# A change to a kernel

A Trainium2 kernel in raw Bass. Each change is traced through the code before it is run; then its result is given, and at the end why.

## The inputs

From the reference program:

~~~python
D_MODEL = 1024
BATCH = 1
SEQ = 256
DEPTH = 2
HEAD_DIM = 64
N_A_LAYERS = DEPTH // 2
N_B_LAYERS = DEPTH - N_A_LAYERS
DIFF_HEADS = D_MODEL // (2 * HEAD_DIM)
DIL_GROUPS = ((128, 1), (512, 4), (2048, 16))
N_GROUPS = len(DIL_GROUPS)
DIL_HEADS = D_MODEL // HEAD_DIM
D_FF = 4 * D_MODEL
ROPE_THETA = 10000.0
BLOCK = 128
LAM_STD = 0.1
EPS = 1e-6
MEM_LEN = 256
CONV_WIDTH = 256
CONV_K = 3
RET_HEADS = 4
RET_QK_DIM = 64
RET_V_DIM = 128
RET_CHUNK = 128
RET_QK = RET_HEADS * RET_QK_DIM
RET_V = RET_HEADS * RET_V_DIM
ROPE_BASE = 10000.0
SG_GROUPS = 4
SG_GROUP_DIM = 64
SG_WIDTH = SG_GROUPS * SG_GROUP_DIM
SG_CHUNK = 128
N_BRANCH = 3
XA_HEADS = 4
XA_HEAD_DIM = D_MODEL // XA_HEADS
D_FF_2 = -(-8 * D_MODEL // (3 * 256)) * 256
IN_WIDTHS = (CONV_WIDTH, CONV_WIDTH, CONV_WIDTH,
             RET_QK, RET_QK, RET_V, RET_V,
             2 * SG_WIDTH,
             N_BRANCH * D_MODEL)
IN_COLS = int(sum(IN_WIDTHS))
_drawn_inputs = setup_inputs
def setup_inputs(seed=0):
    out = dict(first_inputs(seed))
    for name, value in second_inputs(seed + 1).items():
        if name != "x":
            out[name + "_2"] = value
    return out
def setup_inputs(seed=0):
    import zlib
    import numpy as np
    out = dict(_drawn_inputs(seed))
    spreads = {}
    factors = {'a_k_gain': 3.268,
     'a_lam_q1': 8.0,
     'a_sub_gain': 2.84,
     'kv_norm': 8.0,
     'kv_k_gain': 8.0,
     'b_norm': 8.0,
     'b_q_gain': 8.0,
     'norm_mix_2': 3.604,
     'ret_gn_2': 8.0,
     'sg_ln_2': 8.0,
     'norm_xa_2': 8.0,
     'norm_mem_2': 8.0,
     'norm_ffn_2': 5.353,
     'final_norm_2': 2.854}
    for name, (base, spread) in spreads.items():
        noise = np.random.default_rng([zlib.crc32(name.encode()), seed]).standard_normal(out[name].shape)
        drawn = base * np.exp(spread * noise) if base else spread * noise
        out[name] = __import__('jax').numpy.asarray(drawn.astype(out[name].dtype))
    for name, factor in factors.items():
        out[name] = (out[name] * factor).astype(out[name].dtype)
    return out
~~~

## The kernel

This version passes the check below. Parts that the changes do not touch are left out, as marked.

~~~python
import math
from contextlib import ExitStack
import numpy as np
import concourse.bass as bass
from concourse import mybir
from concourse.alu_op_type import AluOpType as ALU
ACT = mybir.ActivationFunctionType
F32, F32R, BF16, I32 = mybir.dt.float32, mybir.dt.float32r, mybir.dt.bfloat16, mybir.dt.int32
X = mybir.AxisListType.X
P = 128
EPS = 1e-6
RAW, SPLIT = 3, 3
# ... lines 13 to 26 left out
    def mark(self, name, key=None, by=1):
        s = self.sem(name)
        self.count[name] += by
        if key is not None:
            assert key not in self.seen, key
            self.seen[key] = (name, self.count[name])
        return s, by
    def at(self, *key):
        if self.known is None:
            self.asked.add(key)
            return self.sem("unknown"), 1
        name, value = self.known[key]
        return self.sem(name), value
# ... lines 40 to 59 left out
def build(nc, a, a_c, out, known):
    S, D = a["x"].shape[1:]
    T = S // P
    KD = D // P
# ... lines 64 to 68 left out
    with ctx:
        M = Marks(nc, ctx, known)
        mark, at = M.mark, M.at
# ... lines 72 to 78 left out
        hT = [(sb(f"hT{i}_hi", [P, KD, S], F32R), sb(f"hT{i}_lo", [P, KD, S], F32R)) for i in range(2)]
        wide = sb("wide", [P, 2 * 3072])
        ident = sb("ident", [P, P])
# ... lines 82 to 105 left out
        ps = ctx.enter_context(nc.psum_tensor("ps", [P, 8, 512], F32))
        ACC, TB, SC, OB = 0, 2, 4, 6
# ... lines 108 to 209 left out
        mst, dst = take(T, 16), take(T, 16)
# ... lines 211 to 246 left out
        def gcol(name, k):
            return gT[:, grow[name] + k:grow[name] + k + 1]
# ... lines 249 to 254 left out
        def settle(eng, ins, name, *key):
            ins.then_inc(*mark(name, key))
            eng.wait_ge(*at(*key))
        def x_ready(v, t, n):
            return ("xload", n) if v == 0 else ("x", v, t, n)
        VMIX = [4 + 3 * l for l in range(L2)]
        XGAIN = {0: "a_norm", 1: "m0", 2: "b", 3: "m1"}
        for l in range(L2):
            XGAIN.update({VMIX[l]: f"mix{l}", VMIX[l] + 1: f"xa{l}", VMIX[l] + 2: f"ffn{l}"})
# ... lines 264 to 273 left out
        B_TURNS = {9: (0, 0, 0), 13: (0, 0, 1), 21: (0, 1, 0), 25: (0, 1, 1), 33: (0, 2, 0), 37: (0, 2, 1),
# ... lines 275 to 283 left out
        def by_position(ap):
            return ap.rearrange("p (r a) -> p a r", r=4)
        def by_token(ap):
            return ap.rearrange("p (a r) -> p a r", r=4)
        @block.sync
        def _(sp):
            for dst_ap, src, key in ((grows[0:N1, 0, :], a["rows"][0:N1], None), (grows[0:N2, 1, :], a["rows"][N1:N1 + N2], None),
                                     (ident[:], a_c["c_ident"], ("constants",))):
                sp.dma_start(dst_ap, src).then_inc(*mark("constants_loaded", key, 16))
            for m, (kc, cols, srcs) in enumerate(tiles):
                slot = m % RAW
                if m >= RAW:
                    sp.wait_ge(*at("lo", m - RAW))
# ... lines 297 to 309 left out
                if m == 1:
                    for dst_ap, src, key in (
                            (cs[:], a_c["c_cs"], None), (csp, a_c["c_cs_split"], None), (heads_in, a["heads"].partition_broadcast(P), None),
                            (wide[:, 0:384 + 2 * 512], a_c["c_mask"], ("constants 2",))):
                        sp.dma_start(dst_ap, src).then_inc(*mark("constants2_loaded", key, 16))
# ... lines 315 to 327 left out
        def _(pe):
            c = Walk()
            def transposes(srcs):
                u = c.tu
                if u >= 2:
                    pe.wait_ge(*at("T free", u - 2))
                for j, s in enumerate(srcs):
                    n = s.shape[0]
# ... lines 336 to 341 stand in the diff
            def turn(src, nk, ready):
                for g in range(nk // 2):
                    for key in ready(g):
                        pe.wait_ge(*at(*key))
                    transposes([src[:, t, k * P:(k + 1) * P] for k in (2 * g, 2 * g + 1) for t in range(T)])
            def tile(h, k0, banks, start, stop, turned=None, free=None, mid=None, early=None):
                m = c.m
                kc, cols, _ = tiles[m]
                hi, lo = h
                pe.wait_ge(*(at("lo", m) if m else at("lo half")))
                n = min(512, cols)
                for half in range(cols // n):
                    for t in range(T):
                        if free is not None:
                            pe.wait_ge(*at(*free(t, half)))
                        for k in range(kc):
                            if turned is not None and t == half == 0 and k % 2 == 0:
                                pe.wait_ge(*at("T free", turned + (k0 + k) // 2))
                            if m == 0 and t == 0 and k == 2:
                                pe.wait_ge(*at("lo", 0))
                            w = k * cols + half * n
                            acc = ps[:, banks[t][half], 0:n]
                            wh, wl = whi[:, m % SPLIT, w:w + n], wlo[:, m % SPLIT, w:w + n]
                            xh, xl = hi[:, k0 + k, t * P:(t + 1) * P], lo[:, k0 + k, t * P:(t + 1) * P]
                            pe.matmul(acc, xh, wh, start=start and k == 0, stop=False)
                            pe.matmul(acc, xh, wl, start=False, stop=False)
                            ins = pe.matmul(acc, xl, wh, start=False, stop=stop and k == kc - 1)
                            if k == kc - 1:
                                ins.then_inc(*mark("products", ("acc", m, t, half)))
                            if early is not None and t == half == 0 and k == kc - 1:
                                early()
                            if mid is not None and (half, t, k) == ((0, T - 1, kc // 2 - 1) if cols == n else (1, 0, kc - 1)):
                                mid()
                c.m += 1
            def chunk(h, turned=None, k0=0, k1=KD, hooks=(None, None), early=None, late=None):
                ch = c.ch
                free = (lambda t, half: ("acc free", ch - 1, t)) if ch else None
                for mid, first in zip(hooks, (early, late)):
                    if k0 < k1:
                        kc = tiles[c.m][0]
                        tile(h, k0, ACCB, k0 == 0, k0 + kc == KD, turned, free if k0 == 0 else None, mid, first)
                        k0 += kc
                if k0 == KD:
# ... lines 385 to 398 stand in the diff
                    transposes([qk_raw[s][:, t, k * P:(k + 1) * P] for k in (2 * g, 2 * g + 1) for t in range(T)])
                return c.tu
            def scores(i, p):
                if p:
                    pe.wait_ge(*at("exp", i, p - 1))
                elif i:
# ... lines 405 to 407 left out
                for t in range(T):
                    a0, b0 = SEGS[t]
                    for h in range(2):
                        r = slice(64 * h, 64 * h + 64)
# ... lines 412 to 420 left out
            def av(i, p):
# ... lines 422 to 427 left out
                col = slice(p * P, (p + 1) * P)
# ... lines 429 to 464 left out
            def b_scores(half, i):
# ... lines 466 to 469 left out
                elif half:
# ... lines 471 to 477 left out
                mine = slice(t * P, (t + 1) * P)
                for g, keys, col in ((0, slice(0, S), slice(0, S)), (1, mine, slice(S, S + P)), (2, mine, slice(S + P, S + 2 * P))):
# ... lines 480 to 509 left out
            def b_hook(hook):
                half, step, p, turned = b_steps(hook)
# ... lines 512 to 523 left out
            def split_scales():
# ... lines 525 to 527 left out
                pick = ident[:].rearrange("p (a r) -> p r a", r=4)
# ... lines 529 to 535 left out
            def up_chunk(turned=None, early=None, slot=None, n=0, mid=None):
                ch = c.ch
                hi, lo = hT[0]
                for k0 in (0, 4):
                    m = c.m
                    pe.wait_ge(*at("lo", m))
                    for nb in range(4):
                        if k0 == 0 and nb % 2 == 0:
                            pe.wait_ge(*at("acc free", ch - 1, nb // 2))
                        for k in range(4):
                            if turned is not None and nb == 0 and k % 2 == 0:
                                pe.wait_ge(*at("T free", turned + (k0 + k) // 2))
                            w = k * 512 + nb * P
                            acc = ps[:, ACC + nb // 2, (nb % 2) * S:(nb % 2 + 1) * S]
                            wh, wl = whi[:, m % SPLIT, w:w + P], wlo[:, m % SPLIT, w:w + P]
                            xh, xl = hi[:, k0 + k, :], lo[:, k0 + k, :]
                            pe.matmul(acc, wh, xh, start=k0 == k == nb % 2 == 0, stop=False)
                            pe.matmul(acc, wh, xl, start=False, stop=False)
                            ins = pe.matmul(acc, wl, xh, start=False, stop=k0 == 4 and k == 3 and nb % 2 == 1)
                        if nb % 2:
                            ins.then_inc(*mark("products", ("acc", m, nb // 2, 0)))
                        if early is not None and k0 == 0 and nb == 1:
                            early()
                        if mid is not None and nb == 1:
                            mid(n + k0 // 4)
                    c.m += 1
                    if k0 == 4:
                        c.ch += 1
                    if slot is not None:
                        slot(n + k0 // 4)
            def mlp(v):
                G = FF // 512
                up_chunk(tx[v], lambda: x_half(v, 1))
                for j in range(1, G + 1):
                    if j < G:
                        up_chunk()
                    for i in range(2):
                        last = j == G and i == 1
                        pe.wait_ge(*at("up lo", v, j - 1, i))
# ... lines 575 to 585 left out
            for n in range(A_UNITS):
                ch = c.ch
                free = (lambda t, half: ("acc free", ch - 1, t)) if ch and n % 2 == 0 else None
                tile(hT[0], 4 * (n % 2), ACCB, n % 2 == 0, n % 2 == 1, tx[0] if n < 6 else None, free)
# ... lines 590 to 608 left out
            turned_at["A end"], turned_at["A chunks"] = c.tu, c.ch
            mlp(1)
            for n in range(B_PRODUCTS):
                ch = c.ch
                half, kind, g = b_chunk(n)
                free = (lambda t, half_: ("acc free", ch - 1, t)) if n % 2 == 0 else None
                def in_tile():
                    if n == 0:
                        x_half(2, 1)
                    if n == 1:
                        turn_kv(0)
                    b_hook(2 * n)
                tile(hT[0] if kind == "q" else hT[1], 4 * (n % 2), ACCB, n % 2 == 0, n % 2 == 1,
                     tx[2] if n < 2 else tkv[0] if n < 4 else None, free, (lambda: turn_kv(1)) if n == 1 else None, in_tile)
                c.ch += n % 2
                if n == 1:
                    split_scales()
                b_hook(2 * n + 1)
            for n in range(B_PRODUCTS, B_PRODUCTS + 4, 2):
                up_chunk(turned_at["mem 2", 0] if n == B_PRODUCTS else None, None, lambda n_: b_hook(2 * n_ + 1), n, lambda n_: b_hook(2 * n_))
            for n in range(B_PRODUCTS + 4, B_MEM):
                ch = c.ch
                free = (lambda t, half_: ("acc free", ch - 1, t)) if n % 2 == 0 else None
# ... lines 632 to 647 left out
            for l in range(L2):
                v = VMIX[l]
                for ci in range(6):
                    chunk(hT[0], tx[v], early=(lambda: x_half(v, 1)) if ci == 0 else None)
# ... lines 652 to 658 left out
                def ret_scores(p):
# ... lines 660 to 662 left out
                    elif l:
                        pe.wait_ge(*at("x", v, T - 1, 1))
                    for h in range(2):
                        r = slice(64 * h, 64 * h + 64)
# ... lines 667 to 671 left out
                def ret_av(p):
                    for h in range(2):
                        pe.wait_ge(*at("sd", l, p, h))
                        col = slice((2 * p + h) * P, (2 * p + h + 1) * P)
# ... lines 676 to 681 left out
                def sgn_turn():
                    uc.append(c.tu)
                    turn(pn[:, :, 2304:2560], 2, lambda g: [("sgn", l, t) for t in range(T)])
                def on_turn():
                    ub.append(c.tu)
# ... lines 687 to 721 left out
                def merged_half(n):
                    tm.append(c.tu)
                    turn(nat[:, :, n * 512:(n + 1) * 512], 4, lambda g: [("merged", l, t, n) for t in range(T)])
                tile(hT[1], 6, DN, False, True, None, None, lambda: merged_half(0))
                chunk(hT[1], tm[0], early=lambda: merged_half(1))
                chunk(hT[1], late=lambda: x_half(v + 1, 0))
                chunk(hT[0], tx[v + 1], early=lambda: x_half(v + 1, 1))
                chunk(hT[0])
                uqx = c.tu
                turn(qn, KD, lambda g: [("qn", l, g // 2, t) for t in range(T)])
                def xa_scores(h):
# ... lines 733 to 735 left out
                    elif h == 0:
                        pe.wait_ge(*at("merged", l, T - 1, 1))
                    for t in range(T):
                        for k in range(2):
                            ins = pe.matmul(ps[:, SC + h % 2, t * S:(t + 1) * S], qT[:, 2 * h + k, t * P:(t + 1) * P],
# ... lines 741 to 765 left out
                chunk(hT[1], t0, early=lambda: xo_half(1))
                chunk(hT[1], late=lambda: x_half(v + 2, 0))
                chunk(hT[0], tx[v + 2], early=lambda: x_half(v + 2, 1))
                tu = []
                def ff_turn():
                    j = len(tu)
                    tu.append(c.tu)
                    turn(fu, 2, lambda g: [("ff", l, j, t) for t in range(T)])
                for j in range(1, NG + 1):
                    if j < NG:
                        chunk(hT[0], early=ff_turn if j == 1 else None)
                    k0 = 2 * ((j - 1) % 2)
                    tile(hT[1], k0, DN, j == 1, j == NG, tu[j - 1] - k0 // 2, None,
# ... lines 779 to 781 left out
        def _(act):
            c = Walk()
            sc = nc.scalar
            CP = ACT.Copy
            def split(m):
# ... lines 787 to 790 left out
                    act.wait_ge(*at("acc", m - SPLIT, T - 1, tiles[m - SPLIT][1] // 1024))
                sc.activation(whi[:, m % SPLIT, :], raw[:, m % RAW, :], CP).then_inc(*mark("hi_ready", ("hi", m)))
            def split_first():
                for half, landed, key in ((slice(0, 1024), ("landed half",), ("hi half",)), (slice(1024, 2048), ("landed", 0), ("hi", 0))):
                    act.wait_ge(*at(*landed))
                    sc.activation(whi[:, 0, half], raw[:, 0, half], CP).then_inc(*mark("hi_ready", key))
# ... lines 797 to 803 stand in the diff
                if gain is None:
# ... lines 805 to 823 stand in the diff
                b = ps[:, TB + u % 2, 0:n]
                if len(dst.shape) == 3:
                    b = b.rearrange("p (k s) -> p k s", k=dst.shape[1])
                sc.activation(dst, b, CP).then_inc(*mark("turned_a", ("T free", u)))
                c.tu += 1
            def skip(n=1):
                c.tu += n
            def stats(v, junk):
                for t in range(T):
                    for n in range(2):
                        act.wait_ge(*at(*x_ready(v, t, n)))
                    if t:
                        act.wait_ge(*at("sumsq", v, t - 1))
                    sc.activation(junk, x[:, t, :], ACT.Square, accum_out=st[:, t:t + 1]).then_inc(
# ... lines 838 to 842 left out
            def out_of_acc(fn, dst, rs=None, n=512, ts=range(T)):
                ch, m = c.ch, c.m - 1
                if rs is not None:
                    act.wait_ge(*at(*rs[1]))
                for t in ts:
                    act.wait_ge(*at("acc", m, t, 0))
                    scale = 1.0 if rs is None else rs[0][:, t:t + 1]
                    ins = sc.activation(dst(t), ps[:, ACC + t, 0:n], fn, scale=scale)
# ... lines 851 to 855 left out
            def exps(i, p):
                act.wait_ge(*at("negmax", i, p))
                for t in range(T):
                    a0, b0 = SEGS[t]
                    for h in range(2):
                        hh = 2 * p + h
                        ins = sc.activation(prob(i, p, h)[:, a0:b0], ps[:, SC + h, a0:b0], ACT.Exp, scale=SCALE,
                                            bias=mst[:, t, hh:hh + 1], accum_out=dst[:, t, hh:hh + 1])
                ins.then_inc(*mark("exps", ("exp", i, p)))
            def b_exps(half, i):
# ... lines 866 to 868 left out
                for h in range(2):
                    ins = sc.activation(b_pr[i % 2][:, h, :], ps[:, SC + 2 * (i % 2) + h, :], ACT.Exp, scale=SCALE,
                                        bias=b_neg[:, i % 2, h:h + 1], accum_out=b_den[:, i % 2, h:h + 1])
                ins.then_inc(*mark("exps", ("b exp", half, i)))
            def b_out(half, p):
                u = c.tu = turned_at["b o", half, p]
                act.wait_ge(*at("T", u))
                src = by_position(ps[:, TB + u % 2, 0:S])
                if half:
                    sc.activation(by_token(hT[1][0][:, 4 + p, :]), src, CP).then_inc(*mark("hi_turned", ("T hi", u)))
                else:
                    sc.activation(by_token(b_o[:, p, :]), src, CP).then_inc(*mark("turned_a", ("T free", u)))
            def b_hook(hook):
                half, step, p, turned = b_steps(hook)
                if p is not None:
                    b_out(half, p)
                if turned is not None:
                    c.tu = turned_at["b p", half, turned]
                    plain(b_pT[turned % 2][:, 0, :])
                if step is not None:
                    b_exps(half, step)
                if hook in B_TURNS:
                    h_, g, s = B_TURNS[hook]
                    c.tu = turned_at["b", h_, g, s]
                    if h_:
# ... lines 894 to 896 left out
                if hook in B_MEM_TURNS:
                    n = B_MEM_TURNS[hook]
                    c.tu = turned_at["mem 2", n]
                    turn(4, hT[0], lambda k: gcol("mem1", 4 * n + k), 4 * n)
            def b_products(n):
                if n < B_PRODUCTS:
# ... lines 903 to 913 left out
                    for tt in range(T):
                        act.wait_ge(*at("acc free", c.ch - 1, tt))
                        act.wait_ge(*(at("sq read", i, 0) if s else at("sq read", i - 1, 1)))
                        sc.activation(sq[:, tt, :], qk_raw[s][:, tt, :], ACT.Square).then_inc(
                            *mark("squares", ("sq", i, s, tt)))
                elif n < B_PRODUCTS + 4:
# ... lines 920 to 922 left out
                    for b in range(2):
                        act.wait_ge(*at("acc", MB + n, b, 0))
                        sc.activation(k2s[k][:, b, :], ps[:, ACC + b, :], CP).then_inc(*mark("acc_out_a", ("acc free", c.ch, b)))
# ... lines 926 to 941 left out
            def mlp(v, l):
                G = FF // 512
                for j in range(G + 1):
                    if j < G:
# ... lines 946 to 951 left out
                        for b in range(2):
                            act.wait_ge(*at("acc", m, b, 0))
                            sc.activation(up_s[:, b, :], ps[:, ACC + b, :], ACT.Relu).then_inc(*mark("acc_out_a", ("acc free", c.ch, b)))
                        c.ch += 1
                        for b in range(2):
                            act.wait_ge(*at("up", v, j, b))
                            k = 4 * (j % 2) + 2 * b
                            sc.activation(hT[1][0][:, k:k + 2, :].rearrange("p k s -> p (k s)"), up_q[:, b, :], CP).then_inc(
# ... lines 960 to 976 left out
            sc.activation(maskb[:], wide[:, 0:384 + 2 * 512], CP).then_inc(
                *mark("masks", ("masks",)))
            act.wait_ge(*at("lam dots"))
            sc.activation(lamt[:, 2:4], lamt[:, 0:2], ACT.Exp).then_inc(*mark("lam_exps", ("lam exps",)))
            def a_turned(n):
# ... lines 982 to 993 left out
                for i in range(NA):
                    if n == (A_FROM[0] + 11, A_MEM + 1)[i]:
                        c.tu = turned_at["o", i]
                        turn(4, hT[1], lambda k: gcol("sub", 0), 4 * i)
            def a_products(n):
                if n < A_UNITS:
                    i, s = n // 6, n % 6 // 2
                    if s == 2:
                        out_of_acc(CP, lambda tt: vbuf[i][:, tt, :], rs_of(0))
# ... lines 1003 to 1009 left out
                    out_of_acc(CP, lambda tt: qk_raw[s][:, tt, :], rs_of(0))
                    for tt in range(T):
# ... lines 1012 to 1014 left out
                        elif i:
                            act.wait_ge(*at("sq read", i - 1, 1))
                        sc.activation(sq[:, tt, :], qk_raw[s][:, tt, :], ACT.Square).then_inc(
                            *mark("squares", ("sq", i, s, tt)))
                elif n < A_UNITS + 4:
                    k = 4 * ((n - A_UNITS) // 2)
                    for b in range(2):
                        act.wait_ge(*at("acc", n, b, 0))
                        sc.activation(kms[:, k + 2 * b:k + 2 * b + 2, :].rearrange("p k s -> p (k s)"), ps[:, ACC + b, :], CP).then_inc(
# ... lines 1024 to 1026 left out
                else:
                    k = (n - A_UNITS - 4) // 2
                    out_of_acc(CP, lambda tt: vms[:, tt, 512 * k:512 * k + 512])
                    same[("mem values", 0, k)] = ("acc free", c.ch - 1, 1)
            def a_squares(i):
# ... lines 1032 to 1034 left out
                for t in range(T):
                    act.wait_ge(*at("av", i, 3))
                    if i == 0:
                        sc.activation(nat[:, t, 0:512], ps[:, OB + t, :], CP).then_inc(*mark("heads_out", ("o out", 0, t)))
                for t in range(T):
# ... lines 1040 to 1042 left out
                    sc.activation(sq[:, t, :], src, ACT.Square).then_inc(*mark("squares", ("o sq", i, t)))
            for n in range(A_OUT):
# ... lines 1045 to 1052 left out
                if n == A_UNITS:
                    c.tu = turned_at["mem"] + turned_at["mem rest"]
                    turn(4, hT[0], lambda k: gcol("mem0", 4 + k), 4)
                a_turned(n)
                if n == 2:
                    act.wait_ge(*at("mem"))
                    for t in range(T):
                        if t:
                            act.wait_ge(*at("sumsq m", 0, t - 1))
                        sc.activation(wide[:, T * D:T * D + D], memr[:, t, :], ACT.Square, accum_out=st[:, 4 + t:5 + t]).then_inc(
# ... lines 1063 to 1066 left out
            mlp(1, 0)
            act.wait_ge(*at("mem stored", 0))
            for n in range(B_OUT):
                if n == 0:
                    begin(2, sq.rearrange("p t c -> p (t c)"))
                else:
# ... lines 1073 to 1079 stand in the diff
                if n % 2 and n < B_MEM:
                    b_products(n)
                b_hook(2 * n + 1)
                if n == B_PRODUCTS + 1:
                    act.wait_ge(*at("acc", MB + B_PRODUCTS - 1, T - 1, 0))
                    for p in range(4):
                        act.wait_ge(*at("T free", turned_at["b o", 0, p]))
                    sc.activation(hT[1][0][:, 0:4, :].rearrange("p k s -> p (k s)"), b_o.rearrange("p k s -> p (k s)"), CP).then_inc(
                        *mark("o_hi", ("b o hi",)))
# ... lines 1089 to 1094 left out
            for l in range(L2):
                v = VMIX[l]
                rs = rs_of(v)
                for ci in range(5):
# ... lines 1099 to 1103 left out
                    out_of_acc(CP, lambda tt: pn[:, tt, 512 * ci:512 * ci + 512], rs)
# ... lines 1105 to 1111 left out
                out_of_acc(CP, lambda tt: pn[:, tt, 2560:2816], rs, 256)
# ... lines 1113 to 1115 left out
                for t in range(T):
                    act.wait_ge(*at("acc free", c.ch - 1, t)); act.wait_ge(*at("acc free", c.ch - 2, t))
                    sc.activation(pn[:, t, 2304:2816], pn[:, t, 2304:2816], ACT.Gelu_apprx_tanh).then_inc(
                        *mark("gelus", ("gelu", l, t)))
                for t in range(T):
                    if l:
                        act.wait_ge(*at("y", l - 1, 2, t, 1))
                    sc.activation(gates[:, t, 2560:3072], pn[:, t, 1792:2304], ACT.Sigmoid).then_inc(
                        *mark("silus", ("sig g", l, t)))
                for gi in range(6):
# ... lines 1126 to 1136 left out
                    if gi == 5:
                        turn(4, hT[1], lambda k: gcol(f"gn{l}", k), 4)
                    out_of_acc(ACT.Sigmoid, lambda tt: gates[:, tt, 512 * gi:512 * gi + 512], rs, ts=[1])
                    if gi == 2:
                        for t in range(T):
                            act.wait_ge(*at("ret av", l, 1))
                            sc.activation(on[:, t, :], ps[:, OB + t, :], CP).then_inc(
                                *mark("heads_out", ("ret out", l, t)))
                    if gi == 3:
                        for t in range(T):
                            act.wait_ge(*at("ret centred", l, t))
                            sc.activation(rop[:, t, :], on[:, t, :], ACT.Square).then_inc(
# ... lines 1149 to 1151 left out
                turn(KD, hT[1])
                chunks_to_x(v + 1)
                for n in range(2):
# ... lines 1155 to 1159 left out
                    out_of_acc(CP, lambda tt: qn[:, tt, 512 * n:512 * n + 512], rs_of(v + 1))
                for g in range(4):
                    plain(qT[:, 2 * g:2 * g + 2, :].rearrange("p k s -> p (k s)"))
                def xexps(h):
# ... lines 1164 to 1166 left out
                    for t in range(T):
                        ins = sc.activation(px[:, t, :], ps[:, SC + h % 2, t * S:(t + 1) * S], ACT.Exp, scale=256 ** -0.5,
# ... lines 1169 to 1173 left out
                for h in range(4):
# ... lines 1175 to 1180 left out
                    for t in range(T):
                        act.wait_ge(*at("xav", l, h))
                        act.wait_ge(*at("xrec", l, h))
                        sc.activation(nat[:, t, h * 256:(h + 1) * 256], ps[:, OB + t, (h % 2) * 256:(h % 2) * 256 + 256], CP,
                                      scale=st[:, 16 + 2 * h + t:17 + 2 * h + t]).then_inc(*mark("heads_out", ("xo", l, h, t)))
                chunks_to_x(v + 2, True)
                rs = rs_of(v + 2)
                for j in range(NG + 1):
                    if j < NG:
# ... lines 1190 to 1198 left out
                        for t in range(T):
# ... lines 1200 to 1202 left out
                            sc.activation(fs[:, t, :], ps[:, ACC + t, 0:256], ACT.Sigmoid, scale=rs[0][:, t:t + 1]).then_inc(
# ... lines 1204 to 1213 left out
        def _(dve):
            c = Walk()
            vec = nc.vector
            def split(m):
# ... lines 1218 to 1220 left out
                dve.wait_ge(*at("hi", m))
                vec.tensor_tensor(wlo[:, m % SPLIT, :], raw[:, m % RAW, :], whi[:, m % SPLIT, :], ALU.subtract).then_inc(
                    *mark("lo_ready", ("lo", m)))
            def split_first():
                for half, landed, hi, lo in ((slice(0, 1024), ("landed half",), ("hi half",), ("lo half",)),
                                             (slice(1024, 2048), ("landed", 0), ("hi", 0), ("lo", 0))):
                    dve.wait_ge(*at(*landed))
                    dve.wait_ge(*at(*hi))
                    vec.tensor_tensor(wlo[:, 0, half], raw[:, 0, half], whi[:, 0, half], ALU.subtract).then_inc(
                        *mark("lo_ready", lo))
# ... lines 1231 to 1237 stand in the diff
                if gain is None:
                    ins = vec.tensor_tensor(lo, b, hi, ALU.subtract)
# ... lines 1240 to 1258 stand in the diff
                q_, i_, y_, t_ = [nw[:, j, 0:n] for j in range(4)]
                settle(dve, vec.tensor_scalar(q_, src, inv, EPS, ALU.mult, ALU.add), "rsqrt_steps", "rsq", key, 0)
                settle(dve, vec.tensor_scalar(i_.bitcast(I32), q_.bitcast(I32), 1, None, ALU.logical_shift_right),
                       "rsqrt_steps", "rsq", key, 1)
                settle(dve, vec.tensor_scalar(y_.bitcast(I32), i_.bitcast(I32), -1.0, float(RSQRT_SEED), ALU.mult, ALU.add),
                       "rsqrt_steps", "rsq", key, 2)
                for k in range(3):
                    settle(dve, vec.scalar_tensor_tensor(t_, y_, -0.5, y_, ALU.mult, ALU.mult), "rsqrt_steps", "rsq", key, 3 + 3 * k)
                    settle(dve, vec.tensor_tensor(i_, t_, q_, ALU.mult), "rsqrt_steps", "rsq", key, 4 + 3 * k)
                    ins = vec.scalar_tensor_tensor(dst_ if k == 2 else y_, i_, 1.5, y_, ALU.add, ALU.mult)
                    if k < 2:
                        settle(dve, ins, "rsqrt_steps", "rsq", key, 5 + 3 * k)
                ins.then_inc(*mark("rsqrt_done", key))
# ... lines 1272 to 1315 left out
            def combine_a(i, p):
# ... lines 1317 to 1320 left out
                settle(dve, vec.reciprocal(rec4, dst[:, :, 2 * p:2 * p + 2]), "a_steps", "rec", i, p)
# ... lines 1322 to 1354 left out
            def b_hook(hook):
                half, step, p, turned = b_steps(hook)
                if step is not None:
                    b_maxes(half, step)
                if p is not None and half:
                    u = turned_at["b o", half, p]
                    dve.wait_ge(*at("T hi", u))
                    vec.tensor_tensor(by_token(hT[1][1][:, 4 + p, :]), by_position(ps[:, TB + u % 2, 0:S]),
                                      by_token(hT[1][0][:, 4 + p, :]), ALU.subtract).then_inc(*mark("lo_turned", ("T free", u)))
                if turned is not None:
                    u = turned_at["b p", half, turned] + 1
                    dve.wait_ge(*at("T", u))
                    vec.tensor_copy(b_pT[turned % 2][:, 1, :], ps[:, TB + u % 2, :]).then_inc(*mark("turned_v", ("T free", u)))
# ... lines 1368 to 1407 left out
            def mlp(v, l):
                G = FF // 512
                for j in range(G + 1):
                    if j == 0:
                        x_half(v, 1)
                    if j < G:
                        tick()
                        tick()
                        for b in range(2):
                            if j:
                                dve.wait_ge(*at("up lo", v, j - 1, b))
# ... lines 1419 to 1422 left out
                        for b in range(2):
                            dve.wait_ge(*at("up hi", v, j, b))
                            k = 4 * (j % 2) + 2 * b
                            hi, lo = [h[:, k:k + 2, :].rearrange("p k s -> p (k s)") for h in hT[1]]
                            vec.tensor_tensor(lo, up_q[:, b, :], hi, ALU.subtract).then_inc(*mark("up_lo", ("up lo", v, j, b)))
# ... lines 1428 to 1440 left out
            def rope_tables(first, last):
                cos_sin = csp if first else cs
                for ti in range(first, last):
# ... lines 1444 to 1447 left out
                ins.then_inc(*mark("tables_ready", ("tables", first)))
            for u, n in ((0, N1), (1, N2)):
                dve.wait_ge(*at("T", u))
                ins = vec.tensor_copy(gT[:, (0, N1)[u]:(0, N1)[u] + n], ps[:, TB + u, 0:n])
# ... lines 1452 to 1456 left out
            vec.tensor_scalar(gcol("sub", 0), gcol("sub", 0), 1.0 - LAM_INIT, None, ALU.mult).then_inc(
# ... lines 1458 to 1471 left out
            settle(dve, vec.tensor_tensor(lamt[:, 4:5], lamt[:, 3:4], lamt[:, 2:3], ALU.subtract), "lambda_steps", "lam", 3)
            vec.tensor_scalar(lamt[:, 5:6], lamt[:, 4:5], -LAM_INIT, None, ALU.add).then_inc(*mark("lambda_steps", ("neg lambda",)))
            for n in range(A_OUT):
# ... lines 1475 to 1488 left out
                if n == A_UNITS - 1:
                    c.tu = turned_at["mem"]
                    turn(4, hT[0], lambda k: gcol("mem0", k))
                if n == A_UNITS:
                    c.tu = turned_at["mem"] + turned_at["mem rest"]
                    turn(4, hT[0], lambda k: gcol("mem0", 4 + k), 4)
                for i in range(NA):
                    if n == A_FROM[i] + 9:
                        norm_o(i)
                    if n == (A_FROM[0] + 11, A_MEM + 1)[i]:
                        c.tu = turned_at["o", i]
                        turn(4, hT[1], lambda k: gcol("sub", 0), 4 * i)
# ... lines 1501 to 1511 left out
            for t in range(T):
                dve.wait_ge(*at("acc", A_OUT - 1, t, 0))
                xx = x[:, t, 512:1024]
                vec.tensor_tensor(xx, ps[:, SC + t, :], xx, ALU.add).then_inc(*mark("residual", ("x", 1, t, 1)))
            mlp(1, 0)
# ... lines 1517 to 1523 stand in the diff
                    tick()
                else:
                    tick()
                b_hook(2 * n)
                if n % 2 and n < B_PRODUCTS:
# ... lines 1529 to 1541 left out
                if n == B_PRODUCTS + 1:
                    dve.wait_ge(*at("b o hi"))
                    hi, lo = [h[:, 0:4, :].rearrange("p k s -> p (k s)") for h in hT[1]]
                    vec.tensor_tensor(lo, b_o.rearrange("p k s -> p (k s)"), hi, ALU.subtract).then_inc(*mark("o_split", ("b o split",)))
# ... lines 1546 to 1553 left out
            for l in range(L2):
# ... lines 1555 to 1568 left out
                vec.tensor_tensor(wsT, ps[:, TB + u % 2, :].rearrange("p (g c) -> p g c", g=4), bc(tril, 1, 4), ALU.mult).then_inc(
# ... lines 1570 to 1580 left out
                for j in (1, 0):
                    d = 2 - j
                    for k in range(2):
                        ins = vec.scalar_tensor_tensor(y[:, k, d:], zT[:, k, :S - d], tap(j, k), y[:, k, d:], ALU.mult, ALU.add)
# ... lines 1585 to 1587 left out
                vec.tensor_tensor(hT[1][1][:, 0:2, :], y, hT[1][0][:, 0:2, :], ALU.subtract).then_inc(*mark("conv_steps", ("conv", l)))
# ... lines 1589 to 1597 left out
                for gi in range(6):
# ... lines 1599 to 1602 left out
                    if gi == 5:
                        turn(4, hT[1], lambda k: gcol(f"gn{l}", k), 4)
# ... lines 1605 to 1628 left out
                    if gi == 2:
                        for t in range(T):
# ... lines 1631 to 1635 left out
                            vec.tensor_tensor(o, o, bc(mean, 2, P), ALU.subtract).then_inc(*mark("gn_steps", ("ret centred", l, t)))
# ... lines 1637 to 1752 left out
        def _(pool):
            g_ = nc.gpsimd
            def rotate(src, d_a, d_b, cos, sin, name, key):
# ... lines 1756 to 1758 left out
                g_.tensor_tensor(src, d_a, d_b, ALU.add).then_inc(*mark(name, key))
# ... lines 1760 to 1825 left out
    T = S // P
# ... lines 1827 to 1853 left out
def kernel(**inputs):
    import concourse.bacc as bacc
    from concourse.bass_utils import run_bass_kernel_spmd
    S, G3 = inputs["x"].shape[1], inputs["kv_k_gain"].shape[0]
# ... lines 1858 to 1875 left out
~~~

## The check

Each version is built for the chip and then run in the instruction-level simulator with its race detector on. The run must end, and the outputs must be finite and agree with the reference within bounds. A version can fail by a data race, a semaphore race, a deadlock, NaN or inf, wrong values, a read of memory that it has not written, or a refusal by the build. The simulator fills memory that was never written with NaN and refuses most reads of bytes that still belong to an earlier tile.

## Change 1, to the kernel above

~~~diff
--- before.py
+++ after.py
@@ -336,6 +336,18 @@
                     ins = pe.transpose(ps[0:s.shape[1], TB + u % 2, j * P:j * P + n], s, ident[0:n, 0:n])
                 ins.then_inc(*mark("transposed", ("T", u)))
                 c.tu += 1
+            def turn_to_places(n):
+                pick = ident[:].rearrange("p (a r) -> p r a", r=4)
+                for g in range(2):
+                    u = c.tu
+                    pe.wait_ge(*at("T free", u - 2))
+                    for j in range(2):
+                        k = 4 * n + 2 * g + j
+                        placed = ps[:, TB + u % 2, j * S:(j + 1) * S].rearrange("p (r b a) -> p b r a", r=4, b=T)
+                        for t in range(T):
+                            ins = pe.transpose(placed[:, t], x[:, t, k * P:(k + 1) * P], pick)
+                    ins.then_inc(*mark("transposed", ("T", u)))
+                    c.tu += 1
             def warm(n):
                 for _ in range(n):
                     pe.transpose(ps[:, OB, 0:P], ident[:], ident[:])
@@ -385,14 +397,20 @@
                     c.ch += 1
             tx = {}
             def x_half(v, n):
-                if v in XGAIN:
+                if v == 2:
+                    if n == 0:
+                        tx[v] = c.tu
+                    for t in range(T):
+                        pe.wait_ge(*at(*x_ready(v, t, n)))
+                    turn_to_places(n)
+                elif v in XGAIN:
                     if n == 0:
                         tx[v] = c.tu
                     turn(x[:, :, n * 512:(n + 1) * 512], 4, lambda g: [x_ready(v, t, n) for t in range(T)])
             tkv = []
             def turn_kv(n):
                 tkv.append(c.tu)
-                turn(x[:, :, n * 512:(n + 1) * 512], 4, lambda g: [])
+                turn_to_places(n)
             def unit_turn(i, s):
                 for g in range(2):
                     pe.wait_ge(*at("rope", i, s))
@@ -797,7 +815,7 @@
             def tick():
                 split(c.m + AHEAD)
                 c.m += 1
-            def hi_of(dst, gain=None, n=512, by_place=False):
+            def hi_of(dst, gain=None, n=512):
                 u = c.tu
                 act.wait_ge(*at("T", u))
                 b = ps[:, TB + u % 2, 0:n]
@@ -805,19 +823,16 @@
                     ins = sc.activation(dst, b, CP)
                 else:
                     for j in range(2):
-                        d, s = dst[:, j * S:(j + 1) * S], b[:, j * S:(j + 1) * S]
-                        if by_place:
-                            d, s = by_position(d), by_token(s)
-                        ins = sc.activation(d, s, CP, scale=gain(j))
+                        ins = sc.activation(dst[:, j * S:(j + 1) * S], b[:, j * S:(j + 1) * S], CP, scale=gain(j))
                 ins.then_inc(*mark("hi_turned", ("T hi", u)))
                 c.tu += 1
-            def turn(nk, dst, gain=None, first=0, by_place=False):
+            def turn(nk, dst, gain=None, first=0):
                 for g in range(nk // 2):
                     d = dst[0][:, first + 2 * g:first + 2 * g + 2, :].rearrange("p k s -> p (k s)")
-                    hi_of(d, None if gain is None else (lambda j: gain(2 * g + j)), 512, by_place)
+                    hi_of(d, None if gain is None else (lambda j: gain(2 * g + j)))
             def x_half(v, n):
                 if v in XGAIN:
-                    turn(4, hT[0], lambda k: gcol(XGAIN[v], 4 * n + k), 4 * n, v == 2)
+                    turn(4, hT[0], lambda k: gcol(XGAIN[v], 4 * n + k), 4 * n)
             def plain(dst, n=512):
                 u = c.tu
                 act.wait_ge(*at("T", u))
@@ -1073,7 +1088,7 @@
                     tick()
                 b_hook(2 * n)
                 if n == 1:
-                    turn(KD, hT[1], lambda k: gcol("kv", k), 0, True)
+                    turn(KD, hT[1], lambda k: gcol("kv", k))
                     u = turned_at["scales"]
                     act.wait_ge(*at("T", u))
                     sc.activation(rsp[:], ps[:, TB + u % 2, 0:T], CP).then_inc(*mark("turned_a", ("T free", u)))
@@ -1231,7 +1246,7 @@
             def tick():
                 split(c.m + AHEAD)
                 c.m += 1
-            def lo_of(hi, lo, gain=None, n=512, by_place=False):
+            def lo_of(hi, lo, gain=None, n=512):
                 u = c.tu
                 dve.wait_ge(*at("T hi", u))
                 b = ps[:, TB + u % 2, 0:n]
@@ -1240,19 +1255,16 @@
                 else:
                     for j in range(2):
                         s = slice(j * S, (j + 1) * S)
-                        l_, b_, h_ = lo[:, s], b[:, s], hi[:, s]
-                        if by_place:
-                            l_, b_, h_ = by_position(l_), by_token(b_), by_position(h_)
-                        ins = vec.scalar_tensor_tensor(l_, b_, gain(j), h_, ALU.mult, ALU.subtract)
+                        ins = vec.scalar_tensor_tensor(lo[:, s], b[:, s], gain(j), hi[:, s], ALU.mult, ALU.subtract)
                 ins.then_inc(*mark("lo_turned", ("T free", u)))
                 c.tu += 1
-            def turn(nk, h, gain=None, first=0, by_place=False):
+            def turn(nk, h, gain=None, first=0):
                 for g in range(nk // 2):
                     hi, lo = [b[:, first + 2 * g:first + 2 * g + 2, :].rearrange("p k s -> p (k s)") for b in h]
-                    lo_of(hi, lo, None if gain is None else (lambda j: gain(2 * g + j)), 512, by_place)
+                    lo_of(hi, lo, None if gain is None else (lambda j: gain(2 * g + j)))
             def x_half(v, n):
                 if v in XGAIN:
-                    turn(4, hT[0], lambda k: gcol(XGAIN[v], 4 * n + k), 4 * n, v == 2)
+                    turn(4, hT[0], lambda k: gcol(XGAIN[v], 4 * n + k), 4 * n)
             def skip(n=1):
                 c.tu += n
             def rsqrt(dst_, src, n, inv, *key):
@@ -1517,7 +1529,7 @@
             for n in range(B_OUT):
                 if n == 0:
                     begin(2)
-                    turn(KD, hT[1], lambda k: gcol("kv", k), 0, True)
+                    turn(KD, hT[1], lambda k: gcol("kv", k))
                 elif n == B_OUT - 1:
                     c.ch = turned_at["B chunks"] - 1
                     add_chunk(3, 0, MB + n - 1)
~~~

### Trace

1. The hunks in order.
- PE gains `turn_to_places(n)`: it writes banks `TB + u % 2` (2 or 3), reads `x` and `ident`, waits on `T free`, marks `transposed`.
- PE `x_half`: for `v == 2` it waits on `x_ready` and calls the new helper; other v unchanged. `turn_kv(n)` calls the helper.
- ACT `hi_of`, `turn`, `x_half`: `by_place` is dropped, so reads of the bank and writes of `hT` hi are contiguous.
- ACT at n == 1: the kv turn loses its `True`.
- DVE `lo_of`, `turn`, `x_half`: the same removal for lo.
- DVE at n == 0: the kv turn loses its `True`.

2. What the old path produced. PE put token s of feature block k at bank column j*256 + s. ACT wrote through `by_position(d)`, "p (r a) -> p a r" with r=4 and a=64, from `by_token(s)`, "p (a r) -> p a r". So hT column 64r + a received token 4a + r. Token 0 goes to 0, token 1 to 64, token 5 to 65, token 128 (a=32, r=0) to 32, token 255 (a=63, r=3) to 255. This is the target layout.

3. What the new path produces. `pick = ident[:].rearrange("p (a r) -> p r a", r=4)` has shape [128, 4, 32], with pick[p, r, a] = ident[p, 4a + r]. The Trainium skill's "TensorE: Matmul & The Clock Gate" gives a PE transpose as `in.T @ identity`, so output element (r, a) is the input row 4a + r of tile t, that is token 128t + 4a + r. `placed` splits 256 columns as (r b a) with b=T=2, a=32, hence `placed[:, t]` element (r, a) is column 64r + 32t + a.

4. Does the column agree with step 2? Token 128t + 4a + r = 4(32t + a) + r, whose position is 64r + 32t + a. Samples: t=0, r=1, a=0 is token 1, column 64. t=1, r=0, a=0 is token 128, column 32. t=1, r=3, a=31 is token 255, column 192+32+31 = 255. All agree, and the two t values interleave in blocks of 32 without overlap, covering 0..255.

5. Are the feature blocks the same? Old `turn` on `x[:, :, n*512:...]` used blocks 2g and 2g+1 of the half, absolute 4n + 2g + j. New: `k = 4 * n + 2 * g + j`. For n=0, g=0: 0, 1; n=0, g=1: 2, 3; n=1, g=1: 6, 7. ACT writes `first + 2 * g` with first = 4n and gains `4 * n + k`; for kv, one turn over KD=8 makes four groups with blocks 0..7, matching `turn_kv(0)` and `turn_kv(1)` with two groups each. The gain is per partition, meaning per feature, so column order does not touch it.

6. Did the semaphore counts move? Old: each half made two `transposes` calls, each one mark ("T", u) and one `c.tu += 1`. New: g in range(2), one mark after four transposes, one increment. x_half(2, 0) and (2, 1) together use four u values, turn_kv four more. `tx[v] = c.tu` is still taken at n == 0 and `tkv.append(c.tu)` precedes the helper. So `T free` waits at `turned + (k0 + k) // 2` name the same u.

7. Is the unconditional wait `at("T free", u - 2)` defined? A negative u - 2 would name a missing key. By v == 2 the gain turns at u = 0, 1 (`for u, n in ((0, N1), (1, N2))`) and x_half of v = 0 and 1 have been issued, so u is well above 2. Keys exist.

8. Bank hazards. At u, PE writes bank 2 + u%2 after `T free` of u-2. That mark comes from DVE `lo_of`, which itself waited for `T hi`, so both ACT and DVE have left the bank. Where the earlier u is a plain turn, the mark comes from its one reader. While PE writes u, readers of u-1 sit in the other bank. The mark rides on the last of four transposes; matmuls complete in program order by the same skill page, so `T` covers all four.

9. Does a strided PSUM output damage a neighbour? "PSUM — Partial Sum Buffer" warns that 1- or 2-byte transposes write pairs of slots. Here `ps` is F32, and `x` is added to in fp32 through VectorE and turned against the same `ident` as before. The pairing rule concerns narrow elements only. A `first_mm` clears bits across the bank but not data, and nothing accumulates in this bank at this u, so the tile t=0 columns survive the t=1 transpose. The innermost run is 32 fp32.

10. Operand legality. The moving operand is [128, 4, 32], steps 1 and 4 elements, 128 columns; the output is [128, 4, 32], steps 64 and 1, inside one 2 KiB bank: the last column for j=1 is 511. Partition comes from dim 0 in all three. `placed[:, t]` leaves trailing dims out, as the DRAM slice `a["rows"][0:N1]` does. The stationary operand is `x[:, t, k*P:(k+1)*P]`, [128, 128]. Could the builder insist on a plain 2-D identity, or ignore its content? The printed `split_scales` builds the identical `pick`, but its use (lines 529 to 535) is left out. The formula of step 3 is what is stated, and a permutation picks one value per output exactly. A small risk remains.

11. Readiness of the data. Old `ready(g)` waited on x_ready(2, t, n) for t = 0, 1 before each group; new waits on both t once before g = 0, which covers g = 1 in the same stream. `turn_kv` had no ready keys and runs after x_half(2, 1) in `in_tile`, so PE has already waited for both halves of `x`. `ident` was loaded and used by PE long before.

12. Consumers of the ACT and DVE sides. `hi_of` reads columns j*256..j*256+255 and writes hT columns in the same order; `lo_of` computes b*gain minus hi at the same columns, so hi + lo pair correctly. The old views are gone on both engines and on both turns (q through v == 2, kv through hT[1]); one side left behind would permute twice, and none printed is. Scales `rsp` stay by position. `by_position` and `by_token` are still defined for `b_out`. A left-out caller passing `by_place` cannot be seen.

13. Other readers. `x` itself stays in token order for the residual, and the marks guarding its later overwrite, tied to the same u, are kept. The mem turns at "mem 2" use their own c.tu and the plain `turn`.

14. Weighing. The permutation, block indices, counts and bank order all close. The riskiest new access is the transpose into `placed[:, t]` with `pick`, closed by the arithmetic of step 4 and by `pe.wait_ge(*at("T free", u - 2))`. What is left is the handling of a permuted 3-D identity. The forecast is a pass.

Verdict before the run: it passes the check (chance of passing: 85 in 100).

### Result

The version passed the check. It also gave the right result on a Trainium2 chip.

## Why change 1 passed

A near version failed with a data race:

~~~text
PsumBankConflict: PSUM bank conflict (core 0): DVE READ(ps) and the earlier Activation READ(ps) both use PSUM bank 2, partitions 0-31, and nothing orders them: the earlier instruction is Activation instruction #218 and engine DVE is only synchronized with Activation instructions through #216.
Prior Instruction I-11482 : ACT Activation out=[dt.float32r@hT1_hi_set+256:[[2048, 128], [1, 256]]] in=[dt.float32@ps_set+1280:[[4096, 128], [1, 256]], 0, dt.float32@gT_set+17:[[160, 128], [1, 1]], 0] func=ActivationFunctionType.Copy  update:S[hi_turned]++1
[cut]
~~~

From that version to this one (the hunks that bear on the fault; 5 others are left out):

~~~diff
--- before.py
+++ after.py
@@ -406,9 +399,17 @@
             def x_half(v, n):
                 if v == 2:
-                    places(n)
+                    if n == 0:
+                        tx[v] = c.tu
+                    for t in range(T):
+                        pe.wait_ge(*at(*x_ready(v, t, n)))
+                    turn_to_places(n)
                 elif v in XGAIN:
                     if n == 0:
                         tx[v] = c.tu
                     turn(x[:, :, n * 512:(n + 1) * 512], 4, lambda g: [x_ready(v, t, n) for t in range(T)])
+            tkv = []
+            def turn_kv(n):
+                tkv.append(c.tu)
+                turn_to_places(n)
             def unit_turn(i, s):
                 for g in range(2):
@@ -633,7 +634,9 @@
                     if n == 0:
                         x_half(2, 1)
+                    if n == 1:
+                        turn_kv(0)
                     b_hook(2 * n)
                 tile(hT[0] if kind == "q" else hT[1], 4 * (n % 2), ACCB, n % 2 == 0, n % 2 == 1,
-                     tx[2] if n < 4 else None, free, None, in_tile, "T lo" if n < 2 else "T free")
+                     tx[2] if n < 2 else tkv[0] if n < 4 else None, free, (lambda: turn_kv(1)) if n == 1 else None, in_tile)
                 c.ch += n % 2
                 if n == 1:
@@ -826,17 +829,8 @@
             def turn(nk, dst, gain=None, first=0):
                 for g in range(nk // 2):
-                    hi_of(dst[0][:, first + 2 * g:first + 2 * g + 2, :].rearrange("p k s -> p (k s)"),
-                          None if gain is None else (lambda j: gain(2 * g + j)))
+                    d = dst[0][:, first + 2 * g:first + 2 * g + 2, :].rearrange("p k s -> p (k s)")
+                    hi_of(d, None if gain is None else (lambda j: gain(2 * g + j)))
             def x_half(v, n):
-                if v == 2:
-                    for g in range(2):
-                        act.wait_ge(*at("T", c.tu))
-                        k0 = 4 * n + 2 * g
-                        for h, gain, key in ((hT[0], "b", "T hi"), (hT[1], "kv", "T hi kv")):
-                            for j in range(2):
-                                ins = sc.activation(h[0][:, k0 + j, :], ps[:, TB + c.tu % 2, j * S:(j + 1) * S], CP, scale=gcol(gain, k0 + j))
-                            ins.then_inc(*mark("hi_turned", (key, c.tu)))
-                        c.tu += 1
-                elif v in XGAIN:
+                if v in XGAIN:
                     turn(4, hT[0], lambda k: gcol(XGAIN[v], 4 * n + k), 4 * n)
             def plain(dst, n=512):
@@ -1095,4 +1089,5 @@
                 b_hook(2 * n)
                 if n == 1:
+                    turn(KD, hT[1], lambda k: gcol("kv", k))
                     u = turned_at["scales"]
                     act.wait_ge(*at("T", u))
@@ -1269,15 +1264,5 @@
                     lo_of(hi, lo, None if gain is None else (lambda j: gain(2 * g + j)))
             def x_half(v, n):
-                if v == 2:
-                    for g in range(2):
-                        k0 = 4 * n + 2 * g
-                        for h, gain, hi, done in ((hT[0], "b", "T hi", "T lo"), (hT[1], "kv", "T hi kv", "T free")):
-                            dve.wait_ge(*at(hi, c.tu))
-                            for j in range(2):
-                                ins = vec.scalar_tensor_tensor(h[1][:, k0 + j, :], ps[:, TB + c.tu % 2, j * S:(j + 1) * S], gcol(gain, k0 + j),
-                                                               h[0][:, k0 + j, :], ALU.mult, ALU.subtract)
-                            ins.then_inc(*mark("lo_turned", (done, c.tu)))
-                        c.tu += 1
-                elif v in XGAIN:
+                if v in XGAIN:
                     turn(4, hT[0], lambda k: gcol(XGAIN[v], 4 * n + k), 4 * n)
             def skip(n=1):
@@ -1545,4 +1530,5 @@
                 if n == 0:
                     begin(2)
+                    turn(KD, hT[1], lambda k: gcol("kv", k))
                 elif n == B_OUT - 1:
                     c.ch = turned_at["B chunks"] - 1
~~~

The easiest place to break is the pair of readers on one transpose bank. ACT's `hi_of` waits on `T`, reads the bank and marks `("T hi", u)` on its last activation. DVE's `lo_of` reads only after `dve.wait_ge(*at("T hi", u))`, then gives `("T free", u)`, which PE awaits before u + 2. The kv copy has its own turn, `turn_kv`, so each u has one ACT set and one DVE set.

The near version served q and kv from one bank. ACT marked `"T hi"` after the two hT[0] activations, then read the same bank twice more for hT[1]. DVE waited only for `"T hi"` before its hT[0] subtraction. The message fits: DVE is synchronized through #216, while #218 writes `hT1_hi_set+256` from `ps_set+1280`, the j = 1 half of bank 2. The later `"T hi kv"` wait came too late. The DVE side is likely that subtraction, since its instruction is cut.

The deciding rule is in the message and the PSUM page: two engines may not use one bank and quadrant unordered, reads included.

The layout also holds: column 64r + 32t + a receives token 128t + 4a + r. The correct chip result covers this version; no chip result is given for the near version.

The trace in hindsight. The forecast was right. Step 8 decided the safety, through DVE waiting on `T hi` before it gives `T free`; steps 3 and 4 decided the values. The result settles step 10's doubt: the permuted three-dimensional `pick` is accepted and yields the right order, on the chip too. Step 12's "Scales `rsp` stay by position" and its remark on callers rested on left-out lines, as did step 13's claim that the marks guarding the overwrite of `x` are kept.

To carry over. When a change alters how many copies ScalarE and VectorE take from one PSUM bank, check that the mark VectorE waits for follows ScalarE's last read of that bank, or that ScalarE's later reads wait for VectorE's, since two unordered reads also conflict.
